# Transformer block: mixed attention and gated feed-forward with seven-product Strassen-type matmuls

A Trainium2 kernel in Tile, and a series of changes to it. Each change is traced through the code, then its result is given.

Weights stream from DRAM into a small ring of `raw` tiles, ScalarE copies each into a high part, VectorE subtracts to get the low part, and TensorE multiplies with these parts in groups of three matmuls that accumulate in PSUM. `tick()` counts half units: it first emits weight preparation from `turns` (and gate copies from `soon`), then loads, then the deferred work that `later` queued in `lag`. After the attention heads and output projections, 44 gate/up blocks of seven products each are combined by `gate0` and `gate`, and pairs of the first 40 are turned into operand terms that `store` writes to the DRAM tiles `scr`. Five chunks of the down projection then read those terms back with `fetch`, into alternating halves of the `term` arrays. Tags with few slots ("ft", "r", and the PSUM tags "proj", "sc", "t", "o") are reused across blocks, and tracked reads and writes order the engines.

## The inputs

The reference program's inputs, by name, type and shape:

~~~text
x: float32 [1, 512, 2048]
norm1_g: float32 [1, 2048]
w_in: float32 [1, 2048, 5656]
cmp_pe_k: float32 [1, 32, 128]
cmp_w1_k: float32 [1, 4096, 256]
cmp_w2_k: float32 [1, 256, 128]
cmp_pe_v: float32 [1, 32, 128]
cmp_w1_v: float32 [1, 4096, 256]
cmp_w2_v: float32 [1, 256, 128]
grp_norm_a: float32 [1, 1024]
grp_norm_b: float32 [1, 1024]
w_out: float32 [1, 2048, 2048]
norm2_g: float32 [1, 2048]
w_gate: float32 [1, 2048, 5632]
w_up: float32 [1, 2048, 5632]
w_down: float32 [1, 5632, 2048]
final_g: float32 [2048]
~~~

## The kernel

This version passes the check below. Parts that the changes do not touch are left out, as marked.

~~~python
import math
from collections import deque
from contextlib import ExitStack
import numpy as np
import concourse.bass as bass
import concourse.tile as tile
from concourse import mybir
from concourse._compat import with_exitstack
F32 = mybir.dt.float32
F32R = mybir.dt.float32r
AF = mybir.ActivationFunctionType
OP = mybir.AluOpType
S = 512
D = 2048
KB = D // 128
HD = 128
NH = 8
FF = 5632
FB = FF // 128
PH = 4
PAIRS = 20
NCH = PAIRS // PH
FC = 2 * PAIRS
OWN = (FB - 1, FB)
PASS2 = tuple(8 * b + a for a in range(8) for b in range(2))
EPS = 1e-6
BIG = 1e30
TWO = 2
AHEAD = (1, 2)
CLOSE = (1, 2, 3, 4)
OFF_QA, OFF_KA, OFF_VA, OFF_QB = 0, 1024, 2048, 3072
OFF_KC, OFF_VC, OFF_KS, OFF_VS, OFF_KW, OFF_VW, OFF_G = 4096, 4352, 4608, 4864, 5120, 5376, 5632
SM_G1, SM_G2, SM_GF, SM_GA, SM_GB, SM_PK, SM_PV = 0, 16, 32, 48, 56, 64, 96
NSM = 128
NCMP = 31
MH, ML, WH, WL = 32, 32, 16, 16
W1_AFTER = {"ks": (0, 0), "kw": (0, 3), "vs": (4, 3), "vw": (3, 3)}
def plan():
    p = [("c", u) for u in range(8)]
    n = 0
    for name in ("ks", "kw", "vs", "vw"):
        for half in range(2):
            p.append(("in", name, 0, half))
            for _ in range(W1_AFTER[name][half]):
                p.append(("w1", n))
                n += 1
    for j in range(NH):
        if j == 4:
            for name in ("ks", "kw", "vs", "vw"):
                for half in range(2):
                    p.append(("in", name, 1, half))
        for name in ("qb", "qa", "ka", "va"):
            for half in range(2):
                p.append(("in", name, j, half))
    for half in (1, 0):
        p += [("out", nb, half) for nb in (range(KB) if half else PASS2)]
    p += [("quad", f, q) for f in range(FB) for q in range(4)]
    p += [("dq", c, m, q) for c in range(NCH) for m in range(4) for q in range(4)]
    return p
IN_OFF = {"ks": OFF_KS, "kw": OFF_KW, "vs": OFF_VS, "vw": OFF_VW, "qb": OFF_QB, "qa": OFF_QA,
          "ka": OFF_KA, "va": OFF_VA}
@with_exitstack
def block_kernel(ctx: ExitStack, tc: tile.TileContext, xt, wst, wdn, smalls, wg, w2c, bias, ident_in, out):
    nc = tc.nc
    ctx.enter_context(tc.manual_schedule())
    units = plan()
    pe, act, dve, pool_e, sp = nc.tensor, nc.scalar, nc.vector, nc.gpsimd, nc.sync
    base = ctx.enter_context(tc.tile_pool(name="base", bufs=1))
    wp = ctx.enter_context(tc.tile_pool(name="wp", bufs=1))
    ps = ctx.enter_context(tc.tile_pool(name="ps", bufs=1, space=bass.MemoryType.PSUM))
    scp = ctx.enter_context(tc.tile_pool(name="scp", bufs=1, space=bass.MemoryType.DRAM))
    def placed(pool, n, at, **kw):
        return pool.tile([128, n + 64], F32R, **kw)[:, at:at + n]
    sm = base.tile([128, NSM], F32, name="sm")
    ident = base.tile([128, 128], F32, name="ident")
    ones = base.tile([128, 128], F32, name="ones")
    slot = {x: base.tile([128, KB * S + 64], F32R, name="a" + x) for x in "hl"}
# ... lines 78 to 81 left out
    warm = ps.tile([128, 512], F32, tag="misc", name="warm")
    for _ in range(12):
        pe.matmul(warm[:, :128], ones, ones, start=True, stop=True)
    raws = {}
    state = {"load": 0, "split": 0}
    LA = 4
    free = {"raw": LA, "rawx": 0}
    tag_of = {}
    n_units = next(u for u, d in enumerate(units) if d[0] == "quad")
    loads = [(u, wst[u], None) for u in range(n_units)]
    for u in range(n_units, len(units), 4):
        a11, a21, a22, a12 = (wst[u + q] for q in range(4))
        loads += [((u, "A11"), a11, None), ((u, "Y"), a21, a22), ((u, "A12"), a12, None), ((u, "X"), a21, None if (u - n_units) // 4 in OWN else a11),
                  ((u, "A22"), a22, None)]
    loads += [(("fin", k), wdn[2 * k:2 * k + 2].rearrange("n p c -> p n c"), None) for k in range(KB // 2)]
    pools = {"raw": wp}
    def load_to(n):
        while state["load"] < min(n, len(loads)):
            tag = max(free, key=lambda t: (free[t], t))
            if not free[tag]:
                return
            free[tag] -= 1
            key, src, more = loads[state["load"]]
            t = pools[tag].tile([128, 1024], F32, tag=tag, name="raw", bufs=LA if tag == "raw" else 2)
            if key in (0, 1):
                for k in range(2):
                    c = slice(512 * k, 512 * k + 512)
                    sp.dma_start(t[:, c], src[:, c])
            elif len(src.shape) == 3:
                sp.dma_start(t.rearrange("p (n c) -> p n c", n=2), src)
            else:
                sp.dma_start(t, src)
            if more is not None:
                pool_e.dma_start(t, more, accum_op=OP.add)
            raws[key] = t
            tag_of[key] = tag
            state["load"] += 1
    def release(key):
        del raws[key]
        free[tag_of[key]] += 1
    late = {}
    lag = deque()
    ring = {}
    def wsplit(n, even):
        if n not in ring:
            ring.pop(n - 3, None)
            ring[n] = wp.tile([128, 2048 + 64], F32R, tag="w", name="w", bufs=3)
        at = MH if even else WH
        return ring[n][:, at:at + 1024], ring[n][:, at + 1024:at + 2048]
    class Job:
        def __init__(self, src, n=None, part=None, prep=None, load=None, dst=None, even=False, done=(), width=1024):
            self.src, self.n, self.part, self.prep, self.load, self.dst = src, n, part, prep, load, dst
            self.even, self.done, self.width = even, done, width
        def first(self):
            if self.load:
                self.load()
            if self.dst:
                self.h, self.l = self.dst()
            else:
                self.h, self.l = wsplit(self.n, self.even)
                if self.part is not None:
                    c = slice(512 * self.part, 512 * self.part + 512)
                    self.h, self.l = self.h[:, c], self.l[:, c]
            act.activation(self.h, self.src(), AF.Copy)
        def second(self):
            dve.tensor_tensor(self.l, self.src(), self.h.bitcast(F32), op=OP.subtract)
            for key in self.done:
                release(key)
    def half_of(u, k):
        return lambda: raws[u][:, 512 * k:512 * k + 512]
    jobs = []
    for u, d in enumerate(units[:n_units]):
        for k in range(2):
            jobs.append(Job(half_of(u, k), load=lambda u=u: load_to(u + 1), even=True, done=(u,) if k else ()))
    n_plain = len(jobs)
    k = 2 * units.index(("out", 0, 1))
# ... lines 158 to 160 left out
    def split_to(n):
        while state["split"] < min(n + 1, n_plain + 1):
            i = state["split"]
            if i < n_plain:
                jobs[i].first()
            if i:
                jobs[i - 1].second()
            state["split"] += 1
    wide = {}
    turns = {}
    soon = {}
    def mm3(o, wh, wl, mh, ml, start, stop):
        pe.matmul(o, wh, mh, start=start, stop=False)
        pe.matmul(o, wh, ml, start=False, stop=False)
        pe.matmul(o, wl, mh, start=False, stop=stop)
    pos = {"half": 0}
    side_hook = [lambda: None]
    def tick():
        i = pos["half"]
        pos["half"] += 1
        if i < n_plain:
            split_to(i + (AHEAD[i] if i < len(AHEAD) else 3))
        for f in soon.pop(i, []) + turns.pop(i, []):
            f()
        load_to(i // 2 + LA + (2 if i // 2 + LA + 2 > n_units else 0) if i < n_plain else len(loads))
        while lag and lag[0][0] <= i:
            lag.popleft()[1]()
        return i
    def next_half():
        i = tick()
        j = jobs[i] if i < n_plain else wide[i]
        return j.h, j.l
    def later(n, f):
        i = len(lag)
        while i and lag[i - 1][0] > pos["half"] + n:
            i -= 1
        lag.insert(i, (pos["half"] + n, f))
    def flush():
        while lag:
            lag.popleft()[1]()
    def run_unit(subs):
        for k in range(0, len(subs), 4):
            h, l = next_half()
            for s in range(4):
                o, mh, ml, st, sp_ = subs[k + s]
                mm3(o, h[:, 128 * s:128 * s + 128], l[:, 128 * s:128 * s + 128], mh, ml, st, sp_)
                if s % 2:
                    side_hook[0]()
    class Rsqrt:
        def __init__(self, cols, width, eps=None):
            nt = len(cols)
            p = ps.tile([128, 512], F32, tag="misc", name="prs")
# ... lines 213 to 215 left out
            rs = base.tile([128, 8, 8], F32, tag="rs", name="rs", bufs=2)
            self.rs = rs
            self.v, self.y, self.z = v, y, z = rs[:, 0, :nt], rs[:, 1, :nt], rs[:, 2, :nt]
            if eps is None:
                dve.tensor_scalar(v, p[:, :32 * nt:32], 1.0 / width, EPS, op0=OP.mult, op1=OP.add)
            else:
                dve.scalar_tensor_tensor(v, p[:, :32 * nt:32], 1.0 / width, eps, op0=OP.mult, op1=OP.add)
            act.activation(y, v, AF.Sqrt)
            dve.reciprocal(y, y)
            dve.scalar_tensor_tensor(z, y, -0.5, v, op0=OP.mult, op1=OP.mult)
            dve.tensor_tensor(z, z, y, op=OP.mult)
            dve.scalar_tensor_tensor(y, z, 1.5, y, op0=OP.add, op1=OP.mult)
        def invert(self):
            dve.tensor_tensor(self.z, self.v, self.y, op=OP.mult)
            dve.tensor_scalar(self.v, self.v, EPS, None, op0=OP.mult)
    class Spread:
        def __init__(self, col, on_act=False):
            self.n = col.shape[-1]
            self.r = base.tile([128, 512], F32, tag="r", name="r", bufs=2)
            for t in range(self.n):
                r = self.r[:, 128 * t:128 * t + 128]
                if on_act:
                    act.activation(r, ident, AF.Copy, scale=col[:, t:t + 1])
                else:
                    dve.tensor_scalar(r, ident, col[:, t:t + 1], None, op0=OP.mult)
        def __call__(self, copy=True, tag="misc", bufs=1):
            pb = ps.tile([128, 512], F32, tag=tag, name="prb", bufs=bufs)
            for t in range(self.n):
                c = slice(128 * t, 128 * t + 128)
                pe.matmul(pb[:, c], ones, self.r[:, c], start=True, stop=True)
            if not copy:
                return pb
            act.activation(self.r[:, :128 * self.n], pb[:, :128 * self.n], AF.Copy)
            return self.r
    def tokens(*accs):
        return [[a[:, 128 * t:128 * t + 128] for a in accs] for t in range(accs[0].shape[-1] // 128)]
    def split_act(i, src, gain):
        act.activation(ah[:, i, :], src, AF.Copy, scale=gain)
        dve.scalar_tensor_tensor(al[:, i, :], src, gain, ah[:, i, :].bitcast(F32), op0=OP.mult,
                                 op1=OP.subtract)
    attn = ExitStack()
    ap_ = attn.enter_context(tc.tile_pool(name="attn", bufs=1))
    osb = ap_.tile([128, KB, S], F32, name="osb")
    gates = ap_.tile([128, 4, 32], F32, name="gates")[:, :, :24]
    kc = ap_.tile([128, 64], F32, name="kc")
    acc = ap_.tile([128, 2, S], F32, name="acc")
    cmp_ = ExitStack()
    cp = cmp_.enter_context(tc.tile_pool(name="cmp", bufs=1))
    kvs = cp.tile([128, 2, 2, 16, 2, 2, 32], F32R, name="kvs")
    wgt = cp.tile([128, KB, 24], F32, name="wgt")
    wgs = cp.tile([128, KB, 2, 24], F32R, name="wgs")
# ... lines 267 to 270 left out
    def tmp(name="tmp"):
        return ap_.tile([128, S], F32, tag="tmp", name=name, bufs=3)
    act.dma_start(sm, smalls)
    xc = {}
    def load_x(k):
        t = tmp("xc")
        sp.dma_start(t, xt[k])
        xc[k] = t
# ... lines 279 to 281 left out
    pc = [ps.tile([128, 512], F32, tag=t, name="pc", bufs=2) for t in ("proj", "proj", "sc", "sc")]
    def square(k, x):
        t = acc[:, 0, :] if k == 0 else cp.tile([128, S], F32, tag="ku", name="xsq", bufs=2)
        act.activation(t, x, AF.Square)
        if k:
            dve.tensor_tensor(acc[:, 0, :], acc[:, 0, :], t, op=OP.add)
# ... lines 288 to 303 left out
    pg = ps.tile([128, 512], F32, tag="o", name="pg")
# ... lines 305 to 311 left out
    def kv_low():
        if pend:
            l, u, h = pend.pop()
            dve.tensor_tensor(l, u, h.bitcast(F32), op=OP.subtract)
    def kv_part(s, g, v):
# ... lines 317 to 323 left out
        u = cp.tile([128, S], F32, tag="ku", name="ku", bufs=2)
# ... lines 325 to 338 left out
    def task():
        (tasks.popleft() if tasks else kv_low)()
    side_hook[0] = task
    gated = []
    def gates_in():
        gated.append(tmp())
        dve.tensor_tensor(gated[0][:48, :], pg[:48, :], r1[:48, :], op=OP.mult)
    tasks.insert(2, gates_in)
    def gates_out():
        t = gated[0]
        p = ps.tile([128, 4, 128], F32, tag="misc", name="pgt")
        for b in range(4):
            pe.transpose(p[:, b, :48], t[:48, 128 * b:128 * b + 128], ident[:48, :48])
        act.activation(gates, p[:, :, :24], AF.Copy)
        dve.tensor_tensor(gates, gates, p[:, :, 24:48], op=OP.add)
        act.activation(gates, gates, AF.Sigmoid)
    hid = {}
    def w1_unit(n):
        s, i = divmod(n, 8)
        if n == 0:
            hid[0] = ps.tile([128, 512], F32, tag="t", name="phid", bufs=2)
            hid[1] = ps.tile([128, 512], F32, tag="t", name="phid", bufs=2)
# ... lines 361 to 372 left out
    def compressed(s):
        pt = ps.tile([128, 512], F32, tag="misc", name="phidt")
# ... lines 375 to 388 left out
        p2 = ps.tile([128, 512], F32, tag="misc", name="pcmp")
# ... lines 390 to 402 left out
    def in_unit(p, half):
        run_unit([(p, ah[:, 8 * half + k, :], al[:, 8 * half + k, :], half == 0 and k == 0,
                   half == 1 and k == 7) for k in range(8)])
    def kvq(tag):
        return ap_ if tag[1] in "sw" else late["pool"]
# ... lines 408 to 419 left out
    def evac_v(p):
        t = tmp()
        dve.tensor_tensor(t, p, r1, op=OP.mult)
        return t
    def v_turn(t, tag):
        p = ps.tile([128, 512], F32, tag="misc", name="pv")
        for b in range(4):
            pe.transpose(p[:, 128 * b:128 * b + 128], t[:, 128 * b:128 * b + 128], ident)
        h = placed(kvq(tag), S, WH, tag=tag + "h", name=tag + "h")
        l = placed(kvq(tag), S, WL, tag=tag + "l", name=tag + "l")
        act.activation(h, p, AF.Copy)
        dve.tensor_tensor(l, p, h.bitcast(F32), op=OP.subtract)
        return (h, l)
    SCALE = -1.0 / math.sqrt(HD)
    def load_bias(i):
        b = late["pool"].tile([128, 640], F32, tag="bias", name="bias", bufs=2)
        sp.dma_start(b, bias[i])
        return b
    class Att:
        def __init__(self, kind, q, k, v, bias_t, gate, o, first, last, done=None):
            self.kind, self.q, self.k, self.v, self.bias = kind, q, k, v, bias_t
            self.gate, self.o, self.first, self.last, self.done = gate, o, first, last, done
            self.e = {}
            self.s_steps = [self.cmp_s] if kind == "cmp" else [lambda: self.s([3]), lambda: self.s([2]),
                                                               lambda: self.s([1, 0])]
            self.t_steps = [self.cmp_t, self.cmp_pv] if kind == "cmp" else [
                lambda: self.t([3]), lambda: self.t([2]), lambda: self.t([1, 0]), self.pv]
        def scale_rows(self, e, den, t, guard):
            if guard:
                dve.tensor_scalar(den, den, 1e-30, None, op0=OP.max)
            dve.reciprocal(den, den)
            if self.gate is None:
                dve.tensor_scalar(e, e, den, None, op0=OP.mult)
            else:
                dve.tensor_scalar(e, e, den, gates[:, t, self.gate:self.gate + 1], op0=OP.mult, op1=OP.mult)
        def s(self, tiles):
            p = ps.tile([128, 512], F32, tag="sc", name="psc", bufs=2)
            e = late["pool"].tile([128, 128 * sum(t + 1 for t in tiles)], F32, tag=f"e{tiles[0]}", name="e")
            st = late["pool"].tile([128, 4], F32, tag="st", name="st", bufs=4)
# ... lines 459 to 479 left out
        def t(self, tiles):
            p = ps.tile([128, 512], F32, tag="t", name="pt", bufs=2)
# ... lines 482 to 495 left out
        def pv(self):
            vh, vl = self.v()
            if self.first:
                self.o["p"] = ps.tile([128, 512], F32, tag="o", name="po")
# ... lines 500 to 509 left out
        def cmp_s(self):
            p = ps.tile([128, 512], F32, tag="sc", name="psc", bufs=2)
            e = late["pool"].tile([128, 4, 32], F32, tag="ec", name="ec")
            e3 = late["e3"]
            st = late["pool"].tile([128, 16], F32, tag="stc", name="stc", bufs=2)
# ... lines 515 to 529 left out
        def cmp_t(self):
            p = ps.tile([128, 512], F32, tag="t", name="pt", bufs=2)
            for t in range(4):
                pe.transpose(p[:96, 128 * t:128 * t + 128], late["e3"][:, t, :, :], ident)
            src = p.rearrange("p (b q) -> p b q", q=128)
            act.activation(et_h[:96, 0:4, :], src[:96], AF.Copy)
            dve.tensor_tensor(et_h[64:96, 0:4, :], src[64:96], et_h[64:96, 0:4, :].bitcast(F32), op=OP.subtract)
        def cmp_pv(self):
            self.o["p"] = ps.tile([128, 512], F32, tag="o", name="po")
            pe.matmul(self.o["p"], self.v(), et_h[:96, 0:4, :], start=True, stop=False)
# ... lines 540 to 542 left out
    SLACK = 2
# ... lines 544 to 584 left out
    def idle():
        return not queue and cur["s"] is None and cur["t"] is None and not cur["ready"]
    class V:
        def __init__(self, x=None):
            self.x = x
        def ready(self):
            return self.x is not None
        def __call__(self):
            return self.x
    first_acc = {0: True, 1: True}
    def head_done(i, grp):
        def f(p):
            act.activation(osb[:, i, :], p, AF.Copy)
            a = acc[:, grp, :]
            if first_acc[grp]:
                act.activation(a, p, AF.Square)
                first_acc[grp] = False
            else:
                t = tmp("osq")
                act.activation(t, p, AF.Square)
                pool_e.tensor_tensor(a, a, t, op=OP.add)
        return f
    def proj_block(upto=None):
        return ps.tile([128, 512], F32, tag="proj", name="pp", bufs=2)
    kv = {}
    n1 = 0
    def kv_group(g, w1):
        nonlocal n1
        for name in ("ks", "kw", "vs", "vw"):
# ... lines 614 to 629 left out
            else:
                kv[name] = V()
                t = evac_v(p)
                queue.append(lambda t=t, name=name, v=kv[name]: setattr(v, "x", v_turn(t, name)))
    kv_group(0, True)
    cmp_.close()
    late["pool"] = attn.enter_context(tc.tile_pool(name="attn2", bufs=1))
    et_h = placed(late["pool"], 13 * 128, MH, name="et_h").rearrange("p (a b) -> p a b", b=128)
    et_l = placed(late["pool"], 13 * 128, ML, name="et_l").rearrange("p (a b) -> p a b", b=128)
    late["e3"] = late["pool"].tile([128, 4, 3, 32], F32, name="ecs")
# ... lines 640 to 642 left out
    for _ in range(2):
        queue.appendleft(lambda: next(comp[1], None))
    side_hook[0] = step
    for j in range(NH):
# ... lines 647 to 652 left out
        for half in range(2):
            in_unit(p, half)
        q = evac(p, "qb", SCALE, True)
        o = {}
        queue.append(Att("cmp", q, kc[:, 32 * g:32 * g + 32],
                         V(et_h[:96, 7 + 3 * g, :]), bb, 3 * j, o, True, False))
        queue.append(Att("sel", q, kv["ks"], kv["vs"], bb, 3 * j + 1, o, False, False))
        queue.append(Att("win", q, kv["kw"], kv["vw"], bb, 3 * j + 2, o, False, True, head_done(8 + j, 1)))
        p = proj_block()
        for half in range(2):
# ... lines 663 to 668 left out
        v = V()
        queue.append(Att("dil", q, k, v, ba, None, {}, True, True, head_done(j, 0)))
        p = proj_block()
        for half in range(2):
            in_unit(p, half)
            if j == NH - 1 and half == 0:
                cur["late"] = 1
                for i in range(8):
                    later(i // 2, lambda i=i: split_act(i, osb[:, 8 + i, :], sm[:, SM_GB + i:SM_GB + i + 1]))
        t = evac_v(p)
        queue.append(lambda t=t, v=v: setattr(v, "x", v_turn(t, "va")))
    ORDER0 = ("P1", "P5", "P2", "P7", "P4", "P6", "P3")
    ORDER = ("P1", "P5", "P6", "P2", "P7", "P3", "P4")
    def at(i, f):
        turns.setdefault(i, []).append(f)
    def quad_jobs(u, order, even, own):
        def raw(k):
            return lambda: raws[u, k]
        def comb(k, to="Y", last=True):
            def f():
                dve.tensor_tensor(raws[u, to], raws[u, to], raws[u, k], op=OP.add)
                if last:
                    release((u, k))
            return f
        r = {"P1": Job(raw("A11"), even=even), "P5": Job(raw("Y")), "P6": Job(raw("Y"), prep=comb("A11", last=not own)),
             "P2": Job(raw("A12")), "P7": Job(raw("X"), prep=comb("A11", "X") if own else None, done=((u, "X"),)),
             "P3": Job(raw("Y"), prep=comb("A12"), done=((u, "Y"),)), "P4": Job(raw("A22"), done=((u, "A22"),))}
        return [r[p] for p in order]
    def kept(nb):
        def f():
            t, n = ("B11", "T1", "B21", "T4", "")[nb // 2 % 5], nb % 2 + (2 if nb > 9 else 0)
            return tuple(slot[t + x][:, WH + 512 * n:WH + 512 * n + 512] for x in "hl")
        return f
    sched = [("g", f, 0) for f in range(FB)] + [("d", c, m) for c in range(NCH) for m in range(4)]
    now_at = n_plain
    for i, (kind, f, m) in enumerate(sched):
        for job in quad_jobs(n_units + 4 * i, ORDER if i else ORDER0, i == 2 or i % 4 == 1, i in OWN):
            job.n = now_at // 2
            wide[now_at] = job
            at(now_at - 4, job.first)
            at(now_at - 3, job.second)
            if job.prep:
                at(now_at - 5, job.prep)
            now_at += 2
    for i in turns:
        if i % 2:
            turns[i].sort(key=lambda f: f.__name__ != "second")
    for nb in range(KB):
        job = wide[now_at] = Job(lambda nb=nb: raws["fin", nb // 2][:, 512 * (nb % 2):512 * (nb % 2) + 512],
                                 dst=kept(nb), done=(("fin", nb // 2),) if nb % 2 else ())
        at(now_at - 4, job.first)
        at(now_at - 3, job.second)
        now_at += 1
    def out_unit(half, tag="proj"):
        p = ps.tile([128, 512], F32, tag=tag, name="pab", bufs=2)
        c = 8 - 8 * half
        run_unit([(p, ah[:, c + k, :], al[:, c + k, :], k == 0, k == 7) for k in range(8)])
        return p
    rest = {}
    def close_attention():
        side_hook[0] = lambda: None
        def norms():
            r = rest["r"] = Rsqrt(tokens(acc[:, 0, :]) + tokens(acc[:, 1, :]), NH * HD)
            r.invert()
        def turn_a():
            rest["a"] = Spread(rest["r"].z[:, :4])
        def turn_q():
            r = rest["r"]
            rest["a"] = rest["a"](False, "o")
            dve.tensor_tensor(r.z[:, 4:], r.y[:, 4:], r.z[:, :4], op=OP.mult)
            rest["q"] = Spread(r.z[:, 4:])
        def close():
            rest["q"] = rest["q"]()
            attn.close()
            ffn = rest["ffn"] = ctx.enter_context(tc.tile_pool(name="ffn", bufs=1))
            for name in ("B11", "T1", "B21", "T4"):
                for x in "hl":
                    slot[name + x] = ffn.tile([128, 2048 + 64], F32R, name=name + x)
                term[name] = tuple(slot[name + x][:, at:at + 2048].rearrange("p (a b) -> p a b", b=256)
                                   for x, at in (("h", MH), ("l", ML)))
            rest["hs"] = ffn.tile([128, KB, S], F32, name="hs")
            pools["rawx"] = ffn
            free["rawx"] = 2
            for nb in range(KB):
                sp.dma_start(rest["hs"][:, nb, :], xt[nb])
            for nb, p in pab:
                later(nb // 2, lambda nb=nb, p=p: add_b(nb, p))
        for i in range(8):
            later(i // 2, lambda i=i: split_act(8 + i, osb[:, i, :], sm[:, SM_GA + i:SM_GA + i + 1]))
        for n, f in zip(CLOSE, (norms, turn_a, turn_q, close)):
            later(n, f)
    def last_steps():
        step()
        if idle():
            close_attention()
    def add_b(nb, p):
        h = rest["hs"][:, nb, :]
        dve.tensor_tensor(h, h, rest["a"], op=OP.mult)
        dve.tensor_tensor(p, p, rest["q"], op=OP.mult)
        dve.tensor_tensor(h, h, p, op=OP.add)
# ... lines 769 to 771 left out
    first = [ps.tile([128, 512], F32, tag="proj", name="pab", bufs=2) for _ in range(2)]
# ... lines 773 to 786 left out
    def ft(name="ft"):
        return ffn.tile([128, S], F32, tag="ft", name=name, bufs=2)
    sacc = ft("sacc")
    LO, HI = slice(0, 256), slice(256, 512)
    def gain2(nb):
        return sm[:, SM_G2 + nb:SM_G2 + nb + 1]
    def high(name, n, src, gain=1.0):
        act.activation(term[name][0][:, n, :], src, AF.Copy, scale=gain)
    def low(name, n, src, gain=None):
        h, l = (a[:, n, :] for a in term[name])
        if gain is None:
            dve.tensor_tensor(l, src, h.bitcast(F32), op=OP.subtract)
        else:
            dve.scalar_tensor_tensor(l, src, gain, h.bitcast(F32), op0=OP.mult, op1=OP.subtract)
    def terms(nb):
        h, k, n = hs[:, nb, :], hs[:, nb % 8, :], nb % 8
        g, gk = gain2(nb), gain2(nb % 8)
        sq = ps.tile([128, S], F32, tag="sc", name="sq", bufs=2)
        t = ps.tile([128, S], F32, tag="t", name="tm", bufs=2)
        def stt(o, a, b, op):
            dve.scalar_tensor_tensor(o, a, b, t[:, LO] if op != OP.bypass else t[:, HI], op0=OP.mult, op1=op)
        def sums():
            if nb:
                dve.tensor_tensor(sacc, sacc, sq, op=OP.add)
        def squares():
            act.activation(sq if nb else sacc, h, AF.Square)
        if nb < 8:
            def s1():
                dve.tensor_tensor(t[:, LO], h[:, LO], h[:, HI], op=OP.subtract)
                squares()
                high("B11", n, h[:, LO], g)
                high("T1", n, t[:, LO], g)
            def s2():
                sums()
                low("B11", n, h[:, LO], g)
                low("T1", n, t[:, LO], g)
            return [s1, s2]
        def s1():
            squares()
            act.activation(t[:, LO], k[:, HI], AF.Copy, scale=gk)
            high("B21", n, h[:, LO], g)
        def s2():
            dve.scalar_tensor_tensor(t[:, LO], h[:, HI], g, t[:, LO], op0=OP.mult, op1=OP.subtract)
            sums()
            low("B21", n, h[:, LO], g)
            high("T3", n, t[:, LO])
        def s3():
            dve.scalar_tensor_tensor(t[:, HI], k[:, LO], gk, t[:, LO], op0=OP.mult, op1=OP.add)
            low("T3", n, t[:, LO])
            high("T2", n, t[:, HI], -1.0)
        def s4():
            dve.scalar_tensor_tensor(t[:, LO], h[:, LO], g, t[:, HI], op0=OP.mult, op1=OP.subtract)
            low("T2", n, t[:, HI], -1.0)
            high("T4", n, t[:, LO], -1.0)
        def s5():
            low("T4", n, t[:, LO], -1.0)
        return [s1, s2, s3, s4, s5]
    for i in range(KB):
        nb = PASS2[i]
        p = out_unit(0)
        later(0, lambda nb=nb, p=p: dve.tensor_tensor(hs[:, nb, :], hs[:, nb, :], p, op=OP.add))
        for i, f in enumerate(terms(nb)):
            later(i + 1, f)
    for n in range(8):
        later(4 + n, lambda n=n: high("B22", n, hs[:, 8 + n, HI], gain2(8 + n)))
        later(5 + n, lambda n=n: low("B22", n, hs[:, 8 + n, HI], gain2(8 + n)))
    OPERAND = {"P1": "B11", "P2": "B21", "P3": "B22", "P4": "T4", "P5": "T1", "P6": "T2", "P7": "T3"}
    BANK = {"P1": "E", "P6": "E", "P7": "E", "P4": "E", "P5": "F", "P3": "F", "P2": "G"}
    TAG = {"E": "proj", "F": "sc", "G": "t"}
    BANK0 = {"P1": ("a", "proj"), "P2": ("a", "proj"), "P7": ("P7", "proj"), "P5": ("P5", "o"), "P4": ("P4", "sc"),
             "P6": ("P6", "sc"), "P3": ("P3", "t")}
    st = {}
    def mm(o, wh, wl, mh, ml, start, stop):
        pe.matmul(o, wh, mh, start=start, stop=False, skip_group_check=True)
        pe.matmul(o, wh, ml, start=False, stop=False, skip_group_check=True)
        pe.matmul(o, wl, mh, start=False, stop=stop, skip_group_check=True)
    def product(kind, f, m, name):
        if kind == "g" and not f:
            key, tag = BANK0[name]
        else:
            key = BANK[name]
            tag = TAG[key]
            if kind == "g" and f == 1:
                tag = {"E": "t", "G": "proj"}.get(key, tag)
        new = name in ("P1", "P5", "P2") or (key == name)
        if new and not (name == "P2" and key == "a"):
            st[key] = ps.tile([128, 512], F32, tag=tag, name=key, bufs=1 if tag == "o" else 2)
        else:
            new = False
        p = st[key]
        th, tl = term[OPERAND[name]]
        for k in range(2):
            i = tick()
            job = wide[i - k]
            for s in range(4):
                c = slice(512 * k + 128 * s, 512 * k + 128 * s + 128)
                n = 4 * k + s if kind == "g" else 4 * ((f + 1) % 2) + s
                o = p[:, 256 * k:256 * k + 256] if kind == "d" else p[:, :256]
                mm(o, job.h[:, c], job.l[:, c], th[:, n, :], tl[:, n, :], new and k == 0 and s == 0, k == 1 and s == 3)
    def add(o, a, b):
        dve.tensor_tensor(o, a, b, op=OP.add)
    def sub(o, a, b):
        dve.tensor_tensor(o, a, b, op=OP.subtract)
    stage = [a[:, 12:16, :].rearrange("p a b -> p (a b)") for a in (ah, al)]
    scr = [scp.tile([128, 14 * 1024], F32, name=f"scr{c}") for c in range(NCH)]
    def st_high(k, n, src):
        act.activation(stage[0][:, 256 * k:256 * k + 256 * n], src, AF.Copy)
    def st_low(k, n, src):
        c = slice(256 * k, 256 * k + 256 * n)
        dve.tensor_tensor(stage[1][:, c], src, stage[0][:, c].bitcast(F32), op=OP.subtract)
    def stt(o, a, b):
        dve.scalar_tensor_tensor(o, a, -1.0, b, op0=OP.mult, op1=OP.subtract)
    def store(i):
        for x in range(2):
            d = scr[i // PH].rearrange("p (x n s c) -> p x n s c", x=2, n=7, s=PH)[:, x, :, i % PH, :]
            sp.dma_start(d, stage[x][:, :1792].bitcast(F32).rearrange("p (n c) -> p n c", c=256))
    NAMES = ("B11", "T1", "B21", "B22", "T2", "T3", "T4")
    def fetch(c, name, x):
        k = 7 * x + NAMES.index(name)
        n = 4 * ((c + 1) % 2)
        sp.dma_start(term[name][x][:, n:n + 4, :].bitcast(F32), scr[c][:, 1024 * k:1024 * k + 1024].rearrange("p (a b) -> p a b", b=256))
    def pair_terms(f, u):
        def even1():
            st["v"] = ps.tile([128, 512], F32, tag="o", name="v")
            act.activation(st["v"][:, HI], u[:, HI], AF.Copy)
        def even2():
            sub(u[:, HI], u[:, LO], u[:, HI])
            st_high(0, 2, u)
        def even3():
            act.activation(st["v"][:, LO], u[:, HI], AF.Copy)
            st_low(0, 2, u)
        def odd1():
            st_high(2, 2, u)
            v = st["v"]
            sub(v[:, HI], u[:, HI], v[:, HI])
            stt(v[:, LO], v[:, LO], u[:, HI])
        def odd2():
            st_low(2, 2, u)
            v = st["v"]
            st_high(4, 2, v)
            stt(u[:, LO], v[:, LO], u[:, LO])
        def odd3():
            st_high(6, 1, u[:, LO])
            st_low(4, 2, st["v"])
            st_low(6, 1, u[:, LO])
        for i, g in enumerate((odd1, odd2, odd3) if f % 2 else (even1, even2, even3)):
            later(i, g)
        if f % 2:
            later(5, lambda: store(f // 2))
    def hidden(f, u):
        h, l = ah[:, 12 + f % PH, :], al[:, 12 + f % PH, :]
        later(0, lambda: act.activation(h, u, AF.Copy, scale=-1.0))
        later(1, lambda: dve.scalar_tensor_tensor(l, u, -1.0, h.bitcast(F32), op0=OP.mult, op1=OP.subtract))
    def gate(f, name):
        p = {k: st[k] for k in "EFG" if k in st}
        def x(k):
            return p[k][:, :256]
        def g1():
            st["g"] = ft()
            act.activation(st["g"][:, LO], x("E"), AF.Copy)
        def g5():
            st["u"] = ft()
            act.activation(st["u"][:, HI], x("F"), AF.Copy)
        def g6():
            act.activation(st["g"][:, HI], x("E"), AF.Copy)
        def g2():
            add(st["g"][:, LO], st["g"][:, LO], x("G"))
        def g7():
            add(st["u"][:, HI], st["u"][:, HI], x("E"))
        def g3():
            g = st["g"]
            add(g[:, HI], g[:, HI], x("F"))
            dve.tensor_tensor(g, g, st["r2"], op=OP.mult)
            act.activation(g, g, AF.Silu)
            later(0, lambda: dve.tensor_tensor(st["u"][:, HI], st["u"][:, HI], g[:, HI], op=OP.mult))
        def g4():
            dve.tensor_tensor(st["u"][:, LO], x("E"), st["g"][:, LO], op=OP.mult)
        if name in ("P1", "P5", "P6") and (f, name) != (1, "P5"):
            soon.setdefault(pos["half"], []).append({"P1": g1, "P5": g5, "P6": g6}[name])
        else:
            later(0, {"P5": g5, "P2": g2, "P7": g7, "P3": g3, "P4": g4}[name])
        if name == "P4":
            later(0, lambda: after_gate(f))
    def after_gate(f):
        (pair_terms if f < FC else hidden)(f, st["u"])
    def gate0(name):
        p = dict(st)
        def x(k):
            return p[k][:, :256]
        def g1():
            st["g"] = ft()
            act.activation(st["g"][:, LO], x("a"), AF.Copy)
        def g6():
            g, u = st["g"], st["u"]
            add(g[:, HI], g[:, LO], x("P6"))
            dve.tensor_tensor(g[:, LO], x("a"), st["r2"][:, LO], op=OP.mult)
            add(u[:, LO], g[:, HI], x("P7"))
            add(u[:, HI], u[:, LO], x("P5"))
            add(u[:, LO], u[:, LO], x("P4"))
            add(g[:, HI], g[:, HI], x("P5"))
        def g3():
            g, u = st["g"], st["u"]
            add(g[:, HI], g[:, HI], x("P3"))
            dve.tensor_tensor(g[:, HI], g[:, HI], st["r2"][:, HI], op=OP.mult)
            act.activation(g, g, AF.Silu)
            later(0, lambda: (dve.tensor_tensor(u, u, g, op=OP.mult), after_gate(0)))
        if name in ("P1", "P6", "P3"):
            later(1 if name == "P6" else 0, {"P1": g1, "P6": g6, "P3": g3}[name])
    def down(m, name):
        p = {k: st[k].rearrange("p (a b) -> p a b", b=256) for k in "EFG" if k in st}
        n1, n2 = slice(2 * m, 2 * m + 2), slice(8 + 2 * m, 10 + 2 * m)
        n, c, op = {"P1": (n1, LO, sub), "P5": (n2, HI, add), "P6": (n1, HI, sub), "P2": (n1, LO, sub),
                    "P7": (n2, HI, add), "P3": (n1, HI, sub), "P4": (n2, LO, add)}[name]
        h = hs[:, n, c]
        later(0, lambda: op(h, h, p[BANK[name]]))
    def scale_in(nb):
        dve.tensor_tensor(hs[:, nb, :], hs[:, nb, :], st["inv"], op=OP.mult)
    for kind, f, m in sched:
        order = ORDER if kind == "d" or f else ORDER0
        for i, name in enumerate(order):
            product(kind, f, m, name)
            if kind == "d":
                down(m, name)
                k = 7 * m + i
                if f + 1 < NCH:
                    if f:
                        due = [k // 2] if k % 2 else []
                    else:
                        due = [n for n in range(14) if k == 7 + n * 3 // 2]
                    for n in due:
                        later(1, lambda c=f + 1, n=n: fetch(c, OPERAND[ORDER[n // 2]], n % 2))
            elif f:
                gate(f, name)
                if f <= KB and name == "P2":
                    later(1, lambda nb=f - 1: scale_in(nb))
                if f == FB - 1:
                    for x in range(2):
                        later(x, lambda name=name, x=x: fetch(0, OPERAND[name], x))
            else:
                if name == "P7":
                    r = st["rs2"] = Rsqrt(tokens(sacc), D, rab.v[:, :4])
                    r.invert()
                    dve.tensor_tensor(r.z, r.z, rab.y[:, :4], op=OP.mult)
                    later(1, lambda r=r: st.update(inv=Spread(r.z, True), r2=Spread(r.y)))
                if name == "P6":
                    st["inv"] = st["inv"](False)
                    act.activation(st["rs2"].rs[:, 7, :1], ones[:, :1], AF.Silu)
                    st["r2"] = st["r2"](tag="t", bufs=2)
                    st["u"] = ft()
                gate0(name)
    def last():
        todo = deque()
        sacc = ft("sacc")
        sqt = ft("sqt")
        eps = st["rs2"].v
        w = {}
        sq = deque()
        def scaled(r, nb, n, th):
            h = hs[:, nb:nb + n, (LO, HI)[th]]
            o = h
            if th:
                if nb % 4 == 0:
                    st["o"] = wp.tile([128, 1024], F32, tag="raw", name="scaled", bufs=LA)
                o = st["o"].rearrange("p (a b) -> p a b", b=256)[:, nb % 4:nb % 4 + n, :]
            dve.tensor_tensor(o, h, r[:, None, :256].to_broadcast([128, n, 256]), op=OP.mult)
            sp.dma_start(out[th, :, nb:nb + n, :], o)
        def square(nb, th):
            c = (LO, HI)[th]
            h = hs[:, nb, c]
            if nb == 0:
                act.activation(sacc[:, c], h, AF.Square)
            else:
                t = sqt[:, (LO, HI)[nb % 2]]
                act.activation(t, h, AF.Square)
                if nb < KB - 1:
                    (dve if nb > 12 else pool_e).tensor_tensor(sacc[:, c], sacc[:, c], t, op=OP.add)
            act.activation(h, h, AF.Copy, scale=sm[:, SM_GF + nb:SM_GF + nb + 1])
        r = None
        for th in range(2):
            c = (LO, HI)[th]
            for nb in range(KB):
                p = ps.tile([128, 512], F32, tag=("proj", "sc", "t")[nb % 3], name="pl", bufs=2)
                if not th:
                    w[nb] = next_half()
                wh, wl = w[nb]
                for i in range(PH):
                    mm3(p[:, :256], wh[:, 128 * i:128 * i + 128], wl[:, 128 * i:128 * i + 128],
                        ah[:, 12 + i, c], al[:, 12 + i, c], i == 0, i == PH - 1)
                if th and nb == 3:
                    r = Rsqrt(tokens(sacc[:, LO], sqt[:, HI]), D, eps[:, :2])
                h = hs[:, nb, c]
# ... lines 1078 to 1122 left out
    def cols(w, c, half):
        return w[1024 * half:1024 * half + 1024, c:c + 128].reshape(8, 128, 128).transpose(1, 0, 2)
# ... lines 1125 to 1153 left out
_OUT = (2, 128, KB, 256)
def kernel(**inputs):
# ... lines 1156 to 1161 left out
    for name, a in laid.items():
        arrays[f"in_{name}_dram"] = a
        args.append(nc.dram_tensor(f"in_{name}_dram", a.shape, mybir.dt.from_np(a.dtype),
                                   kind="ExternalInput").ap())
    args.append(nc.dram_tensor("out_0_dram", _OUT, F32, kind="ExternalOutput").ap())
# ... lines 1167 to 1173 left out
~~~

## The check

Each version is built for the chip and then run in the instruction-level simulator with its race detector on. The run must end, and the outputs must be finite and agree with the reference within bounds. A version can fail by a data race (a PSUM bank conflict among them), a semaphore race, a deadlock, NaN or inf, wrong values, a read of memory that it has not written, or a refusal by the build. The simulator fills memory that was never written with NaN and refuses most reads of bytes that still belong to an earlier tile. Tile gives a tile its slot at its first write; tiles of one tag take their slots in the order in which the code first writes them, while other ready work may be reordered; a deadlock over slots is found when the kernel is built.

## Change 1, to the kernel above

~~~diff
--- before.py
+++ after.py
@@ -21,7 +21,6 @@
 PAIRS = 20
 NCH = PAIRS // PH
 FC = 2 * PAIRS
-OWN = (FB - 1, FB)
 PASS2 = tuple(8 * b + a for a in range(8) for b in range(2))
 EPS = 1e-6
 BIG = 1e30
@@ -91,7 +90,7 @@
     loads = [(u, wst[u], None) for u in range(n_units)]
     for u in range(n_units, len(units), 4):
         a11, a21, a22, a12 = (wst[u + q] for q in range(4))
-        loads += [((u, "A11"), a11, None), ((u, "Y"), a21, a22), ((u, "A12"), a12, None), ((u, "X"), a21, None if (u - n_units) // 4 in OWN else a11),
+        loads += [((u, "A11"), a11, None), ((u, "Y"), a21, a22), ((u, "A12"), a12, None), ((u, "X"), a21, a11),
                   ((u, "A22"), a22, None)]
     loads += [(("fin", k), wdn[2 * k:2 * k + 2].rearrange("n p c -> p n c"), None) for k in range(KB // 2)]
     pools = {"raw": wp}
@@ -168,7 +167,6 @@
             state["split"] += 1
     wide = {}
     turns = {}
-    soon = {}
     def mm3(o, wh, wl, mh, ml, start, stop):
         pe.matmul(o, wh, mh, start=start, stop=False)
         pe.matmul(o, wh, ml, start=False, stop=False)
@@ -180,7 +178,7 @@
         pos["half"] += 1
         if i < n_plain:
             split_to(i + (AHEAD[i] if i < len(AHEAD) else 3))
-        for f in soon.pop(i, []) + turns.pop(i, []):
+        for f in turns.pop(i, ()):
             f()
         load_to(i // 2 + LA + (2 if i // 2 + LA + 2 > n_units else 0) if i < n_plain else len(loads))
         while lag and lag[0][0] <= i:
@@ -681,17 +679,16 @@
     ORDER = ("P1", "P5", "P6", "P2", "P7", "P3", "P4")
     def at(i, f):
         turns.setdefault(i, []).append(f)
-    def quad_jobs(u, order, even, own):
+    def quad_jobs(u, order, even):
         def raw(k):
             return lambda: raws[u, k]
-        def comb(k, to="Y", last=True):
+        def comb(k):
             def f():
-                dve.tensor_tensor(raws[u, to], raws[u, to], raws[u, k], op=OP.add)
-                if last:
-                    release((u, k))
+                dve.tensor_tensor(raws[u, "Y"], raws[u, "Y"], raws[u, k], op=OP.add)
+                release((u, k))
             return f
-        r = {"P1": Job(raw("A11"), even=even), "P5": Job(raw("Y")), "P6": Job(raw("Y"), prep=comb("A11", last=not own)),
-             "P2": Job(raw("A12")), "P7": Job(raw("X"), prep=comb("A11", "X") if own else None, done=((u, "X"),)),
+        r = {"P1": Job(raw("A11"), even=even), "P5": Job(raw("Y")), "P6": Job(raw("Y"), prep=comb("A11")),
+             "P2": Job(raw("A12")), "P7": Job(raw("X"), done=((u, "X"),)),
              "P3": Job(raw("Y"), prep=comb("A12"), done=((u, "Y"),)), "P4": Job(raw("A22"), done=((u, "A22"),))}
         return [r[p] for p in order]
     def kept(nb):
@@ -702,7 +699,7 @@
     sched = [("g", f, 0) for f in range(FB)] + [("d", c, m) for c in range(NCH) for m in range(4)]
     now_at = n_plain
     for i, (kind, f, m) in enumerate(sched):
-        for job in quad_jobs(n_units + 4 * i, ORDER if i else ORDER0, i == 2 or i % 4 == 1, i in OWN):
+        for job in quad_jobs(n_units + 4 * i, ORDER if i else ORDER0, i in (1, 2) or i % 8 == 5):
             job.n = now_at // 2
             wide[now_at] = job
             at(now_at - 4, job.first)
@@ -866,8 +863,6 @@
         else:
             key = BANK[name]
             tag = TAG[key]
-            if kind == "g" and f == 1:
-                tag = {"E": "t", "G": "proj"}.get(key, tag)
         new = name in ("P1", "P5", "P2") or (key == name)
         if new and not (name == "P2" and key == "a"):
             st[key] = ps.tile([128, 512], F32, tag=tag, name=key, bufs=1 if tag == "o" else 2)
@@ -932,7 +927,7 @@
         for i, g in enumerate((odd1, odd2, odd3) if f % 2 else (even1, even2, even3)):
             later(i, g)
         if f % 2:
-            later(5, lambda: store(f // 2))
+            later(8, lambda: store(f // 2))
     def hidden(f, u):
         h, l = ah[:, 12 + f % PH, :], al[:, 12 + f % PH, :]
         later(0, lambda: act.activation(h, u, AF.Copy, scale=-1.0))
@@ -942,7 +937,7 @@
         def x(k):
             return p[k][:, :256]
         def g1():
-            st["g"] = ft()
+            st["g"] = ft() if f > 1 else base.tile([128, S], F32, tag="r", name="r", bufs=2)
             act.activation(st["g"][:, LO], x("E"), AF.Copy)
         def g5():
             st["u"] = ft()
@@ -961,10 +956,7 @@
             later(0, lambda: dve.tensor_tensor(st["u"][:, HI], st["u"][:, HI], g[:, HI], op=OP.mult))
         def g4():
             dve.tensor_tensor(st["u"][:, LO], x("E"), st["g"][:, LO], op=OP.mult)
-        if name in ("P1", "P5", "P6") and (f, name) != (1, "P5"):
-            soon.setdefault(pos["half"], []).append({"P1": g1, "P5": g5, "P6": g6}[name])
-        else:
-            later(0, {"P5": g5, "P2": g2, "P7": g7, "P3": g3, "P4": g4}[name])
+        later(0, {"P1": g1, "P5": g5, "P6": g6, "P2": g2, "P7": g7, "P3": g3, "P4": g4}[name])
         if name == "P4":
             later(0, lambda: after_gate(f))
     def after_gate(f):
@@ -1008,13 +1000,8 @@
             if kind == "d":
                 down(m, name)
                 k = 7 * m + i
-                if f + 1 < NCH:
-                    if f:
-                        due = [k // 2] if k % 2 else []
-                    else:
-                        due = [n for n in range(14) if k == 7 + n * 3 // 2]
-                    for n in due:
-                        later(1, lambda c=f + 1, n=n: fetch(c, OPERAND[ORDER[n // 2]], n % 2))
+                if k % 2 and f + 1 < NCH:
+                    later(1, lambda c=f + 1, k=k: fetch(c, OPERAND[ORDER[k // 4]], k // 2 % 2))
             elif f:
                 gate(f, name)
                 if f <= KB and name == "P2":
~~~

The change removes `OWN` and `soon`, defers gate copies through `later`, drops the bank swap at `f == 1`, moves that block's `g` to tag "r", and reschedules `store` and `fetch`. Two things are to be checked: whether `g5` allocates block 1's `u` only after `even3` has read block 0's, and whether `a`'s last read precedes the first write of block 1's `E` in "proj".

Count ticks from block 0's first; a product takes two, and `later(0, …)` after it lands in the next. Block 0's P3 takes 12 and 13, so `g3` runs in 14, and `after_gate(0)` in 15 queues `even1`, `even2`, `even3` for 16, 17, 18. Block 1's P5 takes 16 and 17 and then queues `g5` for 18. `later` inserts behind entries of the same tick, so `even3` is emitted before `g5`. Tag "ft" also has a free slot by then: block 0's `g` is last read in 15, and block 1's `g` sits in the "r" slot that `inv`'s matmuls finished with after P6.

"proj" has two slots, holding `a` and P7. Block 0's P6 takes 10 and 11, and `later(1, …)` puts `g6` in 13, the last reader of both. Block 1's `E` is first written by the matmuls that follow tick 14, so no read of `a` remains.

`store` for odd block f falls in 14f+23, before the next pair's `even2` in 14f+30.

Verdict: it passes the check.

Result: the version passed the check.

## Change 2, to the kernel above

~~~diff
--- before.py
+++ after.py
@@ -21,7 +21,7 @@
 PAIRS = 20
 NCH = PAIRS // PH
 FC = 2 * PAIRS
-OWN = (FB - 1, FB)
+OWN = tuple(range(3, FB - 1, 2)) + (FB, FB + 1)
 PASS2 = tuple(8 * b + a for a in range(8) for b in range(2))
 EPS = 1e-6
 BIG = 1e30
@@ -91,8 +91,11 @@
     loads = [(u, wst[u], None) for u in range(n_units)]
     for u in range(n_units, len(units), 4):
         a11, a21, a22, a12 = (wst[u + q] for q in range(4))
-        loads += [((u, "A11"), a11, None), ((u, "Y"), a21, a22), ((u, "A12"), a12, None), ((u, "X"), a21, None if (u - n_units) // 4 in OWN else a11),
-                  ((u, "A22"), a22, None)]
+        own = (u - n_units) // 4 in OWN
+        four = {"A11": (a11, None), "Y": (a21, a22), "A12": (a12, None), "X": (a21, None if own else a11),
+                "A22": (a22, None)}
+        names = ("A11", "Y", "A12", "X", "A22") if own or u == n_units else ("Y", "A11", "X", "A12", "A22")
+        loads += [((u, k), *four[k]) for k in names]
     loads += [(("fin", k), wdn[2 * k:2 * k + 2].rearrange("n p c -> p n c"), None) for k in range(KB // 2)]
     pools = {"raw": wp}
     def load_to(n):
@@ -702,7 +705,7 @@
     sched = [("g", f, 0) for f in range(FB)] + [("d", c, m) for c in range(NCH) for m in range(4)]
     now_at = n_plain
     for i, (kind, f, m) in enumerate(sched):
-        for job in quad_jobs(n_units + 4 * i, ORDER if i else ORDER0, i == 2 or i % 4 == 1, i in OWN):
+        for job in quad_jobs(n_units + 4 * i, ORDER if i else ORDER0, i in (1, 2) or i % 8 == 5, i in OWN):
             job.n = now_at // 2
             wide[now_at] = job
             at(now_at - 4, job.first)
@@ -899,12 +902,12 @@
     def store(i):
         for x in range(2):
             d = scr[i // PH].rearrange("p (x n s c) -> p x n s c", x=2, n=7, s=PH)[:, x, :, i % PH, :]
-            sp.dma_start(d, stage[x][:, :1792].bitcast(F32).rearrange("p (n c) -> p n c", c=256))
+            act.dma_start(d, stage[x][:, :1792].bitcast(F32).rearrange("p (n c) -> p n c", c=256))
     NAMES = ("B11", "T1", "B21", "B22", "T2", "T3", "T4")
-    def fetch(c, name, x):
+    def fetch(c, name, x, queue=sp):
         k = 7 * x + NAMES.index(name)
         n = 4 * ((c + 1) % 2)
-        sp.dma_start(term[name][x][:, n:n + 4, :].bitcast(F32), scr[c][:, 1024 * k:1024 * k + 1024].rearrange("p (a b) -> p a b", b=256))
+        queue.dma_start(term[name][x][:, n:n + 4, :].bitcast(F32), scr[c][:, 1024 * k:1024 * k + 1024].rearrange("p (a b) -> p a b", b=256))
     def pair_terms(f, u):
         def even1():
             st["v"] = ps.tile([128, 512], F32, tag="o", name="v")
@@ -932,7 +935,7 @@
         for i, g in enumerate((odd1, odd2, odd3) if f % 2 else (even1, even2, even3)):
             later(i, g)
         if f % 2:
-            later(5, lambda: store(f // 2))
+            later(8, lambda: store(f // 2))
     def hidden(f, u):
         h, l = ah[:, 12 + f % PH, :], al[:, 12 + f % PH, :]
         later(0, lambda: act.activation(h, u, AF.Copy, scale=-1.0))
@@ -942,7 +945,7 @@
         def x(k):
             return p[k][:, :256]
         def g1():
-            st["g"] = ft()
+            st["g"] = ft() if f > 1 else base.tile([128, S], F32, tag="r", name="r", bufs=2)
             act.activation(st["g"][:, LO], x("E"), AF.Copy)
         def g5():
             st["u"] = ft()
@@ -961,10 +964,10 @@
             later(0, lambda: dve.tensor_tensor(st["u"][:, HI], st["u"][:, HI], g[:, HI], op=OP.mult))
         def g4():
             dve.tensor_tensor(st["u"][:, LO], x("E"), st["g"][:, LO], op=OP.mult)
-        if name in ("P1", "P5", "P6") and (f, name) != (1, "P5"):
-            soon.setdefault(pos["half"], []).append({"P1": g1, "P5": g5, "P6": g6}[name])
+        if name in ("P1", "P5", "P6"):
+            soon.setdefault(pos["half"] + (3 if name == "P5" else 0), []).append({"P1": g1, "P5": g5, "P6": g6}[name])
         else:
-            later(0, {"P5": g5, "P2": g2, "P7": g7, "P3": g3, "P4": g4}[name])
+            later(0, {"P2": g2, "P7": g7, "P3": g3, "P4": g4}[name])
         if name == "P4":
             later(0, lambda: after_gate(f))
     def after_gate(f):
@@ -977,21 +980,26 @@
             st["g"] = ft()
             act.activation(st["g"][:, LO], x("a"), AF.Copy)
         def g6():
+            st["g0"] = st["g"]
             g, u = st["g"], st["u"]
             add(g[:, HI], g[:, LO], x("P6"))
-            dve.tensor_tensor(g[:, LO], x("a"), st["r2"][:, LO], op=OP.mult)
             add(u[:, LO], g[:, HI], x("P7"))
-            add(u[:, HI], u[:, LO], x("P5"))
-            add(u[:, LO], u[:, LO], x("P4"))
-            add(g[:, HI], g[:, HI], x("P5"))
+            def more():
+                dve.tensor_tensor(g[:, LO], x("a"), st["r2"][:, LO], op=OP.mult)
+                add(u[:, HI], u[:, LO], x("P5"))
+            def rest():
+                add(u[:, LO], u[:, LO], x("P4"))
+                add(g[:, HI], g[:, HI], x("P5"))
+            later(0, more)
+            later(1, rest)
         def g3():
-            g, u = st["g"], st["u"]
+            g, u = st["g0"], st["u"]
             add(g[:, HI], g[:, HI], x("P3"))
             dve.tensor_tensor(g[:, HI], g[:, HI], st["r2"][:, HI], op=OP.mult)
             act.activation(g, g, AF.Silu)
             later(0, lambda: (dve.tensor_tensor(u, u, g, op=OP.mult), after_gate(0)))
         if name in ("P1", "P6", "P3"):
-            later(1 if name == "P6" else 0, {"P1": g1, "P6": g6, "P3": g3}[name])
+            later({"P1": 0, "P6": 1, "P3": 2}[name], {"P1": g1, "P6": g6, "P3": g3}[name])
     def down(m, name):
         p = {k: st[k].rearrange("p (a b) -> p a b", b=256) for k in "EFG" if k in st}
         n1, n2 = slice(2 * m, 2 * m + 2), slice(8 + 2 * m, 10 + 2 * m)
@@ -1021,7 +1029,7 @@
                     later(1, lambda nb=f - 1: scale_in(nb))
                 if f == FB - 1:
                     for x in range(2):
-                        later(x, lambda name=name, x=x: fetch(0, OPERAND[name], x))
+                        soon.setdefault(pos["half"], []).append(lambda name=name, x=x: fetch(0, OPERAND[name], x, act))
             else:
                 if name == "P7":
                     r = st["rs2"] = Rsqrt(tokens(sacc), D, rab.v[:, :4])
~~~

The change widens `OWN`, reorders loads, moves stores and the first fetches to the `act` queue, and spreads block 0's gate steps over later ticks. Two things are to be checked: whether `g3`, `more` and `rest` read block 0's tiles before block 1 takes their slots, and whether every `raws` entry is loaded before its job under the new load order and six slots.

Count ticks from block 0's first; `tick` runs `soon` before `lag`. `g6` in 13 saves `st["g0"]` and queues `more` for 14 and `rest` for 15. `g3` runs in 16, `after_gate(0)` in 17, `even3` in 20. Block 1's `g1` precedes `g3` in 16, but it writes an "r" tile and `g3` uses `st["g0"]`. `g5` is keyed to 21, so both "ft" slots stay block 0's until then. In PSUM, block 1's `E` ("t", 14) takes the copied `r2` spread's slot, `F` ("sc", 16) follows `rest`, and `G` ("proj", 20) follows `more`'s read of `a`.

For a later block starting at tick s, A11 is released at s-1, or s+3 if own; X and A12 at s+5, Y at s+7, A22 at s+9. Block 0 releases at 3, 5, 5, 7, 9. With six slots and five entries a block, these admit entries two to five of the next block and the first of the one after. Either load order is complete by s+7, while the next block's first job reads A11 at s+10.

Verdict: it passes the check.

Result: the version passed the check.

## Change 3, on top of change 2

~~~diff
--- before.py
+++ after.py
@@ -1016,20 +1016,15 @@
             if kind == "d":
                 down(m, name)
                 k = 7 * m + i
-                if f + 1 < NCH:
-                    if f:
-                        due = [k // 2] if k % 2 else []
-                    else:
-                        due = [n for n in range(14) if k == 7 + n * 3 // 2]
-                    for n in due:
-                        later(1, lambda c=f + 1, n=n: fetch(c, OPERAND[ORDER[n // 2]], n % 2))
+                if k % 2 and f + 1 < NCH:
+                    later(1, lambda c=f + 1, k=k: fetch(c, OPERAND[ORDER[k // 4]], k // 2 % 2))
             elif f:
                 gate(f, name)
                 if f <= KB and name == "P2":
                     later(1, lambda nb=f - 1: scale_in(nb))
                 if f == FB - 1:
                     for x in range(2):
-                        soon.setdefault(pos["half"], []).append(lambda name=name, x=x: fetch(0, OPERAND[name], x, act))
+                        later(x, lambda name=name, x=x: fetch(0, OPERAND[name], x))
             else:
                 if name == "P7":
                     r = st["rs2"] = Rsqrt(tokens(sacc), D, rab.v[:, :4])
~~~

The change starts chunk 1's fetches at the first odd product of chunk 0 and issues chunk 0's fetches through `later` on `sp`. Two things are to be checked: whether each `fetch` into a half of `term` follows the last product reading that half and precedes the first product needing it, and whether `sp` reads of `scr` are ordered after the `act` stores.

Let chunk 0's first tick be 0, so block 43 covers -14 to -1. `fetch(0, …)` writes entries 4 to 7, of 256 columns each, of a `term` operand. Product i of block 43 ends at -13+2i, its fetches run at -12+2i and -11+2i, and chunk 0 needs that operand at 2i. In a chunk starting at b, odd k puts its fetch at b+2k+3. The destination is `4 * ((c + 1) % 2)` with c = f+1, while chunk f reads `4 * ((f + 1) % 2)`: the opposite half, last read by chunk f-1 or, for chunk 0, by block 43. Operand j gets k = 4j+1 and 4j+3, so its second fetch is at b+8j+9, before its use at b+56+2j for every j up to 6.

Each `scr[c]` receives its last `store` from block 8c+7, the latest being block 39, well before block 43. `scr` tiles come from a pool, so each `sp` read carries a tracked dependency on the `act` writes. As the Trainium skill's page "DMA: Bandwidth & Descriptors" states, the completion semaphore gives that order, and a shared queue would not.

Verdict: it passes the check.

Result: the version passed the check.

## Change 4, on top of change 2

~~~diff
--- before.py
+++ after.py
@@ -993,7 +993,7 @@
             later(0, more)
             later(1, rest)
         def g3():
-            g, u = st["g0"], st["u"]
+            g, u = st["g"], st["u"]
             add(g[:, HI], g[:, HI], x("P3"))
             dve.tensor_tensor(g[:, HI], g[:, HI], st["r2"][:, HI], op=OP.mult)
             act.activation(g, g, AF.Silu)
~~~

The change makes `g3` in `gate0` take its gate tile from `st["g"]` instead of `st["g0"]`. Two things are to be checked: whether `st["g"]` still names block 0's tile at the tick when the delayed `g3` runs, given block 1's `g1` in `soon`, and whether `st["u"]` still names block 0's tile when `g3` and `after_gate(0)` read it.

Count ticks from block 0's first. Block 0's P3 takes 12 and 13, and `later(2, …)` puts `g3` in `lag` for 16. Block 1's P1 takes 14 and 15, and `gate(1, "P1")` files `g1` under `soon[16]`. `tick` runs `soon` before `lag`, so `g1` comes first: it rebinds `st["g"]` to a new tile of tag "r" and writes only its `LO` columns. `g3` therefore receives block 1's tile.

`st["u"]` is rebound by `g5`, filed for 18+3 = 21. `g3` reads it in 16 and `after_gate(0)` in 17, so that name is still block 0's.

Tag "r" has two slots. One holds `r2`; the other held `inv`'s `Spread` tile, 512 columns written, and passes to block 1's `g`. `add(g[:, HI], g[:, HI], x("P3"))` reads columns 256 to 511, which nothing has yet written in the new tile (block 1's `g6` fills them in 20), so their bytes still belong to the `Spread` tile and the read is refused. Without that refusal the add would take in the `Spread` tile's leftover values. The later Silu would also overwrite block 1's `LO`, but this read comes first.

Verdict: it reads memory that it has not written, or goes out of bounds.

Result: the version read memory that it had not written, or went out of bounds.

~~~text
RuntimeError: Attempt to read data for sbuf tensor r_7455 (id: 689) accessed memory that's potentially conflicting with
  - r_7321 (line 237, id: 682)
~~~
